# A change to a kernel

A Trainium2 kernel in raw Bass. Each change is traced through the code before it is run; then its result is given, and at the end why.

## The inputs

From the reference program:

~~~python
D_MODEL = 1024
BATCH = 1
SEQ = 256
DEPTH = 2
HEAD_DIM = 64
DIL_PAIRS = ((128, 1), (512, 4), (2048, 16))
N_DIL_GROUPS = len(DIL_PAIRS)
DIL_HEADS_PER_GROUP = 4
DIL_HEADS = N_DIL_GROUPS * DIL_HEADS_PER_GROUP
SB_HEADS = 4
DIL_WIDTH = DIL_HEADS * HEAD_DIM
SB_WIDTH = SB_HEADS * HEAD_DIM
DIL_OUT_WIDTH = DIL_HEADS_PER_GROUP * HEAD_DIM
N_BRANCHES = 2
IN_COLS = 3 * DIL_WIDTH + 3 * SB_WIDTH + N_BRANCHES * D_MODEL
D_FF = 2816
CONV_WIDTH = 3
ROPE_THETA = 500000.0
ROPE_DIM = HEAD_DIM // 4
Q_BLOCK = 128
NORM_EPS = 1e-5
MAX_POS_OFFSET = 4096
MASK_VALUE = -1e30
DEPTH_2 = 1
D_MIX = D_MODEL
GDN_WIDTH = D_MIX // 2
GDN_HEAD_DIM = 128
GDN_HEADS = GDN_WIDTH // GDN_HEAD_DIM
GDN_CHUNK = 64
LRU_WIDTH = D_MIX - GDN_WIDTH
LRU_BLOCKS = 8
LRU_BLOCK_DIM = LRU_WIDTH // LRU_BLOCKS
LRU_C = 8.0
CONV_WIDTH_2 = 4
D_FF_2 = 4 * D_MODEL
EPS = 1e-6
SPLIT_SIZES = (3 * GDN_WIDTH, GDN_WIDTH, GDN_HEADS, GDN_HEADS, LRU_WIDTH, LRU_WIDTH)
IN_COLS_2 = sum(SPLIT_SIZES)
def setup_inputs(seed=0):
    out = dict(first_inputs(seed))
    for name, value in second_inputs(seed + 1).items():
        if name != "x":
            out[name + "_2"] = value
    return out
def setup_inputs(seed=0):
    import zlib
    import numpy as np
    out = dict(_drawn_inputs(seed))
    spreads = {}
    factors = {'conv_b': 3.338,
     'norm_mix_w_2': 3.584,
     'gdn_norm_w_2': 18.183,
     'lru_conv_b_2': 10.263,
     'lru_gate_a_b_2': 200.0,
     'lru_gate_x_b_2': 64.0,
     'norm_mlp_w_2': 11.406,
     'final_norm_w_2': 21.888}
    for name, (base, spread) in spreads.items():
        noise = np.random.default_rng([zlib.crc32(name.encode()), seed]).standard_normal(out[name].shape)
        drawn = base * np.exp(spread * noise) if base else spread * noise
        out[name] = __import__('jax').numpy.asarray(drawn.astype(out[name].dtype))
    for name, factor in factors.items():
        out[name] = (out[name] * factor).astype(out[name].dtype)
    return out
~~~

## The kernel

This version passes the check below. Parts that the changes do not touch are left out, as marked.

~~~python
from contextlib import ExitStack
import numpy as np
import concourse.bass as bass
from concourse import mybir
F32 = mybir.dt.float32
F32R = mybir.dt.float32r
I32 = mybir.dt.int32
ACT = mybir.ActivationFunctionType
ALU = mybir.AluOpType
P = 128
T = 256
NB = T // P
D = 1024
KD = D // P
DEPTH = 2
# ... lines 16 to 25 left out
FF_TILES = FF // P
# ... lines 27 to 30 left out
GH = 4
# ... lines 32 to 64 left out
BANK_SC, BANK_T, BANK_O = 3, 5, 7
Y_ORDER = ((0, 0), (0, 1), (1, 0), (1, 1))
Y_BANKS = (BANK_SC, BANK_SC + 1, BANK_T + 1, BANK_O)
# ... lines 68 to 145 left out
def lru_blocks(a):
    out = np.zeros((P, 2, LT, P), np.float32)
    for n, name in enumerate(("lru_gate_a_w_2", "lru_gate_x_w_2")):
# ... lines 149 to 152 left out
class Slab:
    def __init__(self, n, stage, src, chunks, cols, index):
        self.n, self.stage, self.src, self.chunks, self.cols, self.index = n, stage, src, chunks, cols, index
        self.tiles = []
        self.freed = None
class Plan:
    def __init__(self, w):
# ... lines 160 to 165 left out
        for l in range(DEPTH):
# ... lines 167 to 179 left out
            for half, (f0, n) in enumerate(PARTS1):
# ... lines 181 to 195 left out
        for half, r in (("lru", GH * P), ("gdn", 0)):
            for c in range(4):
                self.add((2, "out", half), w["w_out_2"][0][r:r + LT * P, 256 * c:256 * c + 256], "xs")
        for half, (f0, n) in enumerate(PARTS2):
# ... lines 200 to 205 left out
            for p in range(n // 2):
                r = (f0 + 2 * p) * P
                self.add((2, "down", half), w["w_ff2_2"][0][r:r + 2 * P, :], None)
                self.slabs[-1].freed = ("y_piece", p + 1)
# ... lines 210 to 223 left out
        index = len(self.stages.setdefault(stage, []))
# ... lines 225 to 247 left out
    def place(self):
        self.banks, self.at = [], []
        room = 0
        for t, kind in enumerate(self.kinds):
# ... lines 252 to 268 left out
    def due(self, name, value):
        fresh = value > self.covered.get(name, 0)
        if fresh:
            self.covered[name] = value
        return fresh
# ... lines 274 to 279 left out
SEMS = [
# ... lines 281 to 283 left out
    "x_turned", "x_tile", "square", "sq_added", "xg_full", "xg_hi", "xg_lo", "stat_sum", "var", "rs_guess", "rstd", "rtok_sum", "rtok",
# ... lines 285 to 287 left out
    "hid_hi", "hid_lo",
    "gate_raw", "gate", "ya_gated", "yb_gated", "mixed",
    "a_tile", "a_tap", "a_conv", "a_silu", "a_scaled", "h_tile", "r_tile", "r_square",
    "c_tile", "c_tap", "c_conv", "c_silu", "b_rows", "b_turned", "ba_tile", "lg_tile", "z_tile", "z_silu",
    "d_cum", "d_rows", "d_sum", "d_spread", "d_turned", "d_kk", "d_x0", "d_ax", "d_x", "d_xt", "d_new", "d_state", "d_pred",
    "d_out", "e_beta", "e_rate", "e_shift", "e_log", "e_decay", "e_cum", "e_last", "e_edec", "e_ecum", "e_erow",
# ... lines 294 to 300 stand in the diff
    plan = Plan(w)
    with ExitStack() as ctx:
        S = {n: ctx.enter_context(nc.semaphore(n)) for n in SEMS}
        def sb(name, cols, dt=F32):
            return ctx.enter_context(nc.sbuf_tensor("sb_" + name, [P, cols], dt))[:, :]
        raw = sb("raw", SLOTS * SLAB)
        w_hi = sb("w_hi", SLOTS * SLAB, F32R)
        w_lo = sb("w_lo", SLOTS * SLAB, F32R)
        xt = sb("xt", KD * T)
        xg_hi = sb("xg_hi", KD * T, F32R)
# ... lines 311 to 321 left out
        psum = ctx.enter_context(nc.psum_tensor("psum", [P, 8, 512], F32))
        def C(name, a=0, b=None):
            at, n = CONST_COLS[name]
            return cst[:, at + a:at + (n if b is None else b)]
# ... lines 326 to 336 left out
        def tl(buf, i, n=T):
            return buf[:, i * n:(i + 1) * n]
# ... lines 339 to 371 left out
        gain_rows, y_out = scratch[:, 0:D], scratch[:, D:3 * D]
# ... lines 373 to 376 left out
        def part(buf, s):
            i = s.n % SLOTS
            return buf[:, i * SLAB:i * SLAB + s.chunks * s.cols]
# ... lines 380 to 394 left out
        def xg_parts(i):
            return tl(xg_hi, i), tl(xg_lo, i)
        def hid_parts(first=0):
            return lambda i: (hid_hi(first + i), hid_lo(first + i))
        def by_chunk(buf, s):
            return part(buf, s).rearrange("p (k c) -> p k c", k=s.chunks)
# ... lines 401 to 416 left out
        Y_VAR, Y_GUESS, Y_TMP, Y_RS = (sm(4 + NB * i, NB) for i in range(4))
# ... lines 418 to 454 left out
        def _(eng):
            q = Count()
            eng.dma_start(cst[:, 0:EARLY], consts_d[:, 0:EARLY]).then_inc(S["load_consts"], 16)
            for s in plan.slabs:
                if s.n >= SLOTS:
                    name, value = plan.slabs[s.n - SLOTS].low
                    if q.due(name, value):
                        eng.wait_ge(S[name], value)
                eng.dma_start(by_chunk(raw, s), s.src.rearrange("(k p) c -> p k c", p=P))\
                    .then_inc(S[f"slab_in{s.n % SLOTS}"], 16)
                if s.n == 0:
                    eng.dma_start(par, params_d).then_inc(S["load_params"], 16)
                    for n in range(4):
                        cols = slice(n * 2 * P, (n + 1) * 2 * P)
                        eng.dma_start(x_in.rearrange("p (b d) -> p b d", b=NB)[:, :, cols],
                                      w["x"][0].rearrange("(b p) d -> p b d", p=P)[:, :, cols]).then_inc(S[f"load_x{n}"], 16)
                if s.n == 2:
                    eng.dma_start(COS.bitcast(I32), w["positions"].to_broadcast([P, T])).then_inc(S["load_pos"], 16)
                    eng.dma_start(cst[:, EARLY:], consts_d[:, EARLY:]).then_inc(S["load_rest"], 16)
                if s.stage == (2, "in") and s.index == 3:
                    if q.due("q_tile", 12 * DEPTH):
                        eng.wait_ge(S["q_tile"], 12 * DEPTH)
                    eng.dma_start(l_w, lru_d).then_inc(S["load_lru"], 16)
                if s.stage == (2, "up", 0) and s.index == 3:
                    if q.due("x_tile", KD + 24 * DEPTH + 2 * KD):
                        eng.wait_ge(S["x_tile"], KD + 24 * DEPTH + 2 * KD)
                    if q.due("hid_lo", LO_BEFORE_MLP):
                        eng.wait_ge(S["hid_lo"], LO_BEFORE_MLP)
# ... lines 483 to 490 stand in the diff
        @block.tensor
        def _(pe):
            q = Count()
            def mul(ps, lhsT, rhs, start=True, stop=True):
                return nc.tensor.matmul(ps, lhsT, rhs, start=start, stop=stop, skip_group_check=True)
            def sides(s, t, j):
                c = slice(j * P, j * P + P)
                ps = main_bank(t)[0:s.cols, :] if s.kind == "ba" else main_bank(t)
                return ps, c, lambda a: by_parity(a)[:, j, :] if s.kind == "vd" else a[:, c]
            def main_tile(s, t, j, act, base, k0=0, first=True, last=True, middle=None, chunks=None):
# ... lines 501 to 512 stand in the diff
                if first and chunks[0] == 0 and half == 0 and bank >= RING:
                    for before in plan.banks[bank - RING]:
                        for name, value in plan.readers[before]:
                            if q.due(name, value):
                                pe.wait_ge(S[name], value)
# ... lines 518 to 521 left out
                for k in chunks:
                    if q.due(act[1], base + k0 + k + 1):
                        pe.wait_ge(S[act[1]], base + k0 + k + 1)
                    if middle and k == 3 * s.chunks // 4:
                        middle()
                    starts = first and k == 0
# ... lines 528 to 538 left out
            def low_tile(s, t, j, act, k0=0, last=True, chunks=None):
                chunks = chunks or range(s.chunks)
                name, value = s.low
                if q.due(name, value):
                    pe.wait_ge(S[name], value)
                lo = by_chunk(w_lo, s)
                ps, c, mine = sides(s, t, j)
                for k in chunks:
                    ends = last and k == s.chunks - 1
                    if plan.kinds[t] in plan.WIDE:
                        mm = mul(ps, lo[:, k, c], hid_hi(act[2] + k0 + k), False, ends)
                        continue
                    ah, al = act[0](k0 + k)
                    if s.kind in ("v", "vd"):
                        mm = mul(ps, mine(ah), lo[:, k, :], False, ends)
                    else:
                        mm = mul(ps, lo[:, k, :] if s.kind == "ba" else lo[:, k, c], ah, False, ends)
                if last and chunks[-1] == s.chunks - 1:
                    mm.then_inc(S["main_tile"], 1)
                return mm
            def slab_two(s, act, base, between, amid=lambda i: None):
                for j, t in enumerate(s.tiles):
                    main_tile(s, t, j, act, base, middle=lambda: amid(2 * s.index + j))
                    between(2 * s.index + j)
            def down(stage, base, n):
                for s in plan.stages[stage]:
                    last = s.index % 2 == 1
                    tiles = s.tiles if last else plan.slabs[s.n + 1].tiles
                    for j, t in enumerate(tiles):
# ... lines 568 to 570 left out
            def stat(two=False):
                kinds = 2 if two else 1
                pe.wait_ge(S["sq_added"], q.next("sq_added", (KD - 1) * kinds))
                for n in range(kinds):
                    mul(psum[:, BANK_T + n, 0:T], C("ones"), SUMS[n]).then_inc(S["stat_sum"], 1)
# ... lines 576 to 616 left out
            for l in range(DEPTH):
# ... lines 618 to 653 left out
                def dil_a(pu):
# ... lines 655 to 660 left out
                    for g, (at, keys) in enumerate(((0, T), (T, P), (T + P, P))):
# ... lines 662 to 681 left out
                def dil_c(pu):
# ... lines 683 to 690 left out
                    for i, (g, kb) in enumerate(dil_blocks(qb)):
# ... lines 692 to 697 left out
                for s in plan.stages[(l, "in")]:
# ... lines 699 to 713 left out
                    def between(i):
                        if i == (0 if l else 2):
                            stat()
                        if i == (3 if l else 5):
                            token_factor(2 * l + 1, True)
                    if s.raw:
                        for j in range(2):
                            between(2 * s.index + j)
                    elif s.index == (0 if l else 1):
                        opening(s, xg, xg_base, between)
                    else:
                        slab_two(s, xg, xg_base, between)
# ... lines 726 to 739 left out
                for half, (f0, n) in enumerate(PARTS1):
                    for s in plan.stages[(l, "up", half)]:
                        if half or s.index:
                            slab_two(s, xg, xg_base, lambda i: None)
                        else:
                            opening(s, xg, xg_base, lambda i: None if i else stat())
# ... lines 746 to 773 left out
            def norm_sums(first, src, read):
                if q.due(*read):
                    pe.wait_ge(S[read[0]], read[1])
                for c in range(4):
                    if q.due("e_square", first + c + 1):
                        pe.wait_ge(S["e_square"], first + c + 1)
                    mul(psum[0:8, BANK_O, 0:T], C("pick", 7 - c, 15 - c), tl(src, c), c == 0, c == 3)\
                        .then_inc(S["d_sum"], 1)
            def spread(bank, rows):
                for n, c in enumerate(rows):
# ... lines 784 to 794 left out
            def turn_blocks(bank, src):
                for h in range(GH):
                    for half, rows in enumerate(HALVES):
# ... lines 798 to 803 left out
            def level_ax(lv):
                for b in range(NB):
                    if q.due("e_x", 2 * (lv - 1) + b + 1):
                        pe.wait_ge(S["e_x"], 2 * (lv - 1) + b + 1)
                    for h in range(GH):
# ... lines 809 to 812 left out
                        for half, rows in enumerate(HALVES):
# ... lines 814 to 816 left out
            def level_x(lv):
                for b in range(NB):
# ... lines 819 to 822 left out
                    for h in range(GH):
# ... lines 824 to 827 left out
                        for half, rows in enumerate(HALVES):
# ... lines 829 to 904 left out
                mm.then_inc(S["d_out"], 1)
            def spread_out():
                if q.due("e_rs", 1):
                    pe.wait_ge(S["e_rs"], 1)
                spread(BANK_SC, (0, 1))
# ... lines 910 to 915 stand in the diff
                        if i == 18:
                            turn_x(5)
                            level_ax(6)
                        else:
                            turn_x(i // 3 * 2 - 7)
                            level_ax(i // 3 * 2 - 6)
                    if i in (13, 16):
                        level_x(i // 3 * 2 - 6)
                    if i == 13:
                        norm_sums(0, sq, ("e_kdec", 1))
# ... lines 926 to 933 stand in the diff
                        decay_rows()
                    if i == 7:
                        products_k()
                    if i == 9:
                        first_x(0)
                    if i == 10:
                        level_ax(1)
                    if i in (11, 14, 17):
                        level_x(i // 3 * 2 - 5)
                    if i in (13, 16):
                        turn_x(i // 3 * 2 - 6)
                        level_ax(i // 3 * 2 - 5)
                    if i in (13, 14):
                        products_q(i - 13)
                    if 15 <= i < 19:
                        gate_logits(i - 15)
                    if i == 19:
                        turn_x(6)
                    if i in (19, 20):
                        turn_v(i - 19)
                    if i == 20:
                        new_first()
                    if i == 21:
                        state_behind()
                    if i == 22:
                        predicted()
                    if i == 23:
                        new_second()
                    if i == 24:
                        rule_out()
                    if i == 25:
                        norm_sums(4, o_square, ("e_vtok", 2))
                if s.kind == "ba":
                    for chunks in (range(0, KD - 3), range(KD - 3, KD)):
                        main_tile(s, s.tiles[0], 0, xg, xg_base, chunks=chunks)
                    between(0)
                else:
                    slab_two(s, xg, xg_base, between, amid)
            xg_base += KD
            def residual():
                if q.due("x_tile", X_TOTAL):
                    pe.wait_ge(S["x_tile"], X_TOTAL)
                for n, (b, half) in enumerate(Y_ORDER):
                    for i in range(4):
                        nc.tensor.matmul(psum[:, Y_BANKS[n], i * P:i * P + P], tl(xt, 4 * half + i)[:, b * P:b * P + P],
                                         C("ident"), start=i == 0, stop=False, is_transpose=True, skip_group_check=True)
            def by_token(s, b):
# ... lines 981 to 985 left out
                for half in range(2):
                    c = slice(512 * half, 512 * half + 512)
                    ps = psum[:, Y_BANKS[NB * b + half], :]
                    for k in range(2):
# ... lines 990 to 992 left out
                        ends = s is plan.stages[(2, "down", LAST)][-1] and k == 1
# ... lines 994 to 996 left out
                    if ends:
                        mm.then_inc(S["y_sum"], 1)
                return mm
            for s in plan.stages[(2, "out", "lru")]:
                if s.index == 0:
                    for chunks in (range(0, 2), range(2, LT)):
                        for j, t in enumerate(s.tiles):
                            main_tile(s, t, j, (hid_parts(GH), "hid_lo", GH), hid_base, chunks=chunks)
# ... lines 1005 to 1010 left out
            for half, (f0, n) in enumerate(PARTS2):
                def between(i):
                    if i == half == 0:
                        stat()
                    if i == 4 and half == LAST:
                        residual()
                for s in plan.stages[(2, "up", half)]:
                    if half or s.index:
                        slab_two(s, xg, xg_base, between)
                    else:
                        opening(s, xg, xg_base, between)
# ... lines 1022 to 1025 left out
            for s in pieces[:-2]:
                for b in range(NB):
                    mm = by_token(s, b)
                mm.then_inc(S["y_piece"], 1)
# ... lines 1030 to 1033 left out
        def _(act):
# ... lines 1035 to 1038 left out
            def f(out_, in_, func, **kw):
                return nc.scalar.activation(out_, in_, func, **kw)
            def split(n):
# ... lines 1042 to 1051 left out
                f(part(w_hi, s), part(raw, s), ACT.Copy).then_inc(S["split_hi"], 1)
# ... lines 1053 to 1057 left out
            def square_room(m, kinds=1, n=0):
# ... lines 1059 to 1064 left out
                    if n == kinds - 1:
                        q.next("sq_added", adds)
                        q.next("stat_sum", sums)
                if m >= 2:
                    if q.due("sq_added", q.taken["sq_added"] - adds + kinds * (max(m - 2, 1) - 1) + n + 1):
# ... lines 1070 to 1080 stand in the diff
                f(GUESS, VAR, ACT.Ln).then_inc(S["act_step"], q.one("act_step"))
                act.wait_ge(S["act_step"], q.sent["act_step"])
                f(GUESS, GUESS, ACT.Exp, scale=-0.5).then_inc(S["rs_guess"], 1)
            def hid_high(i, src):
                f(hid_hi(i), src, ACT.Copy).then_inc(S["hid_hi"], 1)
            def first_square(m):
                f(tl(sq, m % 4), tl(xt, m), ACT.Square).then_inc(S["square"], 1)
# ... lines 1088 to 1090 left out
            for m in range(KD):
                if q.due("x_tile", m + 1):
                    act.wait_ge(S["x_tile"], m + 1)
                f(tl(xg_full, m), tl(xt, m), ACT.Copy, scale=col("norm_mix0", m)).then_inc(S["xg_full"], q.one("xg_full"))
# ... lines 1095 to 1099 left out
                for i in range(2 * m - 10, 2 * m - 8 if m < KD - 1 else KD):
                    if i >= 0:
                        act.wait_ge(S["xg_full"], i + 1)
                        f(tl(xg_hi, i), tl(xg_full, i), ACT.Copy).then_inc(S["xg_hi"], 1)
# ... lines 1104 to 1110 left out
            for l in range(DEPTH):
                guess()
                slabs = plan.stages[(l, "in")]
                for s in slabs:
                    tick = s.index - TICK0
                    def sb_tick(h):
# ... lines 1117 to 1123 left out
                        f(log, log, ACT.Exp, scale=-1.0).then_inc(S["act_step"], q.one("act_step"))
# ... lines 1125 to 1130 left out
                    def dil_turned(u):
                        if q.due("dil_turned", 8 * l + u + 1):
                            act.wait_ge(S["dil_turned"], 8 * l + u + 1)
                        f(pT_of(u), psum[:, BANK_T + u % 2, :], ACT.Copy).then_inc(S["dil_pT"], 1)
                    def dil_exp(u):
                        if q.due("dil_masked", 8 * l + u + 1):
                            act.wait_ge(S["dil_masked"], 8 * l + u + 1)
                        f(prob_of(u), prob_of(u), ACT.Exp, scale=-1.0,
                                 bias=dil_bias[:, u:u + 1], accum_out=dil_den[:, u:u + 1]).then_inc(S["dil_exp"], 1)
                    def take(s):
                        if s.kind in ("v", "vd"):
                            first = 0 if s.kind == "v" else NB
                            for j, t in enumerate(s.tiles):
# ... lines 1144 to 1148 left out
                                f(tl(v_tok, j, 1024)[:, v0:v0 + T], main_bank(t), ACT.Copy,
                                  scale=rtok[:, first + j:first + j + 1]).then_inc(S["v_tile"], 1)
# ... lines 1151 to 1169 left out
                    if tick <= 0:
                        take(s)
                        split(s.n + SLOTS)
                        if l == 0 and s.index == 1:
# ... lines 1174 to 1176 left out
                            f(COS, SINR, ACT.Sin, scale=0.5).then_inc(S["sine"], 1)
# ... lines 1178 to 1184 left out
                for i in range(2):
                    f(by_parity(hid_hi(10 + i)), parted(tl(psum[:, BANK_O, :], i)), ACT.Copy).then_inc(S["hid_hi"], 1)
                sbr, sa = plan.stages[(l, "proj")]
                for n, (kind, m) in enumerate(PROJ_ORDER):
# ... lines 1189 to 1206 left out
                for half, (f0, n) in enumerate(PARTS1):
                    for s in plan.stages[(l, "up", half)]:
# ... lines 1209 to 1211 left out
                        for j in range(2):
                            i = f0 + s.index // 2 * 2 + j
                            r = i % 4
                            if s.kind == "fa":
# ... lines 1216 to 1218 left out
                                f(tl(y_conv, r), tl(AB, r, T + 2)[:, 2:], ACT.Identity,
                                         scale=col(f"conv_w{l}", 2 * FF_TILES + i), bias=col(f"conv_b{l}", i))\
# ... lines 1221 to 1251 left out
            def soft_log(dst, src):
                f(dst, src, ACT.Abs).then_inc(S["act_step"], q.one("act_step"))
                act.wait_ge(S["act_step"], q.sent["act_step"])
                f(dst, dst, ACT.Exp, scale=-1.0).then_inc(S["act_step"], q.one("act_step"))
# ... lines 1256 to 1262 left out
            def row_guess():
# ... lines 1264 to 1266 left out
                f(N_GUESS, N_GUESS, ACT.Exp, scale=-0.5).then_inc(S["e_guess"], 1)
# ... lines 1268 to 1275 left out
            def v_token(b):
# ... lines 1277 to 1280 left out
                for h in range(GH):
                    ins = f(tl(v_tk, GH * b + h, P), psum[:, BANK_O, h * P:h * P + P], ACT.Copy,
                            scale=k_norm[:, GH * b + h:GH * b + h + 1])
                ins.then_inc(S["e_vtok"], 1)
            def new_values(b, dst):
# ... lines 1286 to 1289 left out
                for h in range(GH):
                    ins = f(tl(dst, h, P), psum[:, BANK_SC, h * P:h * P + P], ACT.Copy,
                            scale=k_gain[:, GH * b + h:GH * b + h + 1])
                ins.then_inc(S["e_new"], 1)
            def turned_x(lv):
                for b in range(NB):
# ... lines 1296 to 1299 left out
                    if lv == LEVELS - 1:
                        f(whole[HALVES[0], :, HALVES[1]], turned_[HALVES[0]], ACT.Copy).then_inc(S["e_xt"], 1)
                    elif lv == LEVELS - 2:
                        f(whole[HALVES[0], :, HALVES[0]], turned_[HALVES[0]], ACT.Copy)
                        f(whole[HALVES[1], :, HALVES[1]], turned_[HALVES[1]], ACT.Copy).then_inc(S["e_xt"], 1)
                    else:
                        f(tl(XC, b), psum[:, pair(b)[1], 0:T], ACT.Copy).then_inc(S["e_xt"], 1)
            def tap(s):
                act.wait_ge(S["c_tile"], q.next("c_tile", 2))
                for j, t in enumerate(s.tiles):
                    c = s.conv + j
                    lru = c >= 12
                    f(main_bank(t), tl(cbuf, c % 4, T + 3)[:, 3:],
                      ACT.Identity, scale=col("lru_conv", 3 * LT + c - 12) if lru else col("gdn_conv", 36 + c),
                      bias=col("lru_conv_b", c - 12) if lru else zero_col).then_inc(S["c_tap"], 1)
            def silu(s):
                if q.due("c_conv", 2 * s.index):
                    act.wait_ge(S["c_conv"], 2 * s.index)
                for j, t in enumerate(s.tiles):
                    f(tl(qkv, s.conv + j), main_bank(t), ACT.Silu).then_inc(S["c_silu"], 1)
            guess()
            for s in plan.stages[(2, "in")]:
# ... lines 1322 to 1326 left out
                if n == 1:
                    if q.due("ba_tile", 1):
                        act.wait_ge(S["ba_tile"], 1)
                    f(beta.rearrange("p (b c) -> p b c", b=NB), ba_v[:, :, 0:4], ACT.Exp, scale=-1.0).then_inc(S["e_beta"], 1)
# ... lines 1331 to 1353 left out
                    f(GUESS, GUESS, ACT.Exp, scale=-0.5).then_inc(S["rs_guess"], 1)
# ... lines 1355 to 1362 left out
                if n == 4:
                    for b in range(NB):
                        if q.due("d_x0", b + 1):
                            act.wait_ge(S["d_x0"], b + 1)
                        f(tl(XX, b), psum[:, pair(b)[0], 0:T], ACT.Copy).then_inc(S["e_x"], 1)
# ... lines 1368 to 1370 left out
                if n == 5:
# ... lines 1372 to 1376 left out
                    f(k_guess, k_guess, ACT.Exp, scale=-0.5).then_inc(S["e_kguess"], 1)
# ... lines 1378 to 1409 left out
                if n == 10:
# ... lines 1411 to 1417 left out
                    for t in range(LT):
                        f(l_a[t], tl(l_r, t), ACT.Exp, scale=l_rate[:, t:t + 1]).then_inc(S["l_decay"], q.one("l_decay"))
                    if q.due("d_state", 1):
                        act.wait_ge(S["d_state"], 1)
                    f(state, psum[:, BANK_SC + 1, :], ACT.Copy).then_inc(S["e_state"], 1)
                    if q.due("d_xt", last_level):
                        act.wait_ge(S["d_xt"], last_level)
                    for t in range(LT):
                        f(tl(l_t, t), tl(l_r, t), ACT.Tanh, scale=l_rate[:, t:t + 1]).then_inc(S["l_tanh"], q.one("l_tanh"))
# ... lines 1427 to 1431 left out
                if n == 11:
# ... lines 1433 to 1441 left out
                    f(l_scan, l_scan, ACT.Tanh, scale=GELU_C).then_inc(S["l_gelu"], 1)
                    if q.due("l_minus", 1):
                        act.wait_ge(S["l_minus"], 1)
                    f(l_t, l_t, ACT.Sqrt, scale=-1.0).then_inc(S["l_root"], 1)
# ... lines 1446 to 1477 left out
            for half, (f0, n) in enumerate(PARTS2):
# ... lines 1479 to 1490 left out
            for b in range(NB):
                for half in range(2):
                    act.wait_ge(S["y_sum"], NB * b + half + 1)
                    f(tl(sq, half, 512), psum[:, Y_BANKS[NB * b + half], :], ACT.Square, scale=D ** -0.5,
                      accum_out=Y_SUM[half][:, b:b + 1]).then_inc(S["y_square"], 1)
                act.wait_ge(S["y_var"], b + 1)
# ... lines 1497 to 1502 stand in the diff
            v = nc.vector
            def stt(out_, a, scalar, b, op0, op1):
                return v.scalar_tensor_tensor(out=out_, in0=a, scalar=scalar, in1=b, op0=op0, op1=op1)
            def split(n):
                if n >= len(plan.slabs) or plan.slabs[n].low[0] != "split_lo":
# ... lines 1508 to 1513 left out
            def x_low(m, gain):
                dve.wait_ge(S["xg_hi"], q.next("xg_hi"))
                stt(tl(xg_lo, m), tl(xt, m), gain(m), tl(xg_hi, m).bitcast(F32), ALU.mult, ALU.subtract)\
                    .then_inc(S["xg_lo"], 1)
            def x_add(m, t):
                if q.due("main_tile", paired(t)):
                    dve.wait_ge(S["main_tile"], paired(t))
                if plan.kinds[t] == "xs":
                    v.tensor_tensor(tl(xt, m), tl(xt, m), main_bank(t), ALU.add).then_inc(S["x_tile"], 1)
                    return
                bank = whole_bank(t)
                v.tensor_tensor(tl(xt, m), tl(xt, m), bank[:, 0:T], ALU.add).then_inc(S["dve_step"], q.one("dve_step"))
                dve.wait_ge(S["dve_step"], q.sent["dve_step"])
                v.tensor_tensor(tl(xt, m), tl(xt, m), bank[:, T:2 * T], ALU.add).then_inc(S["x_tile"], 1)
            def x_stage(slabs, gain, ahead=2, x_first=False):
                for s in slabs:
                    for j, t in enumerate(s.tiles):
                        m = t - first_tile(slabs)
                        x_add(m, t)
                        if gain and len(slabs) == 4 and s is slabs[2] and j and not x_first:
                            split(slabs[1].n + SLOTS)
                        if gain and m:
                            x_low(m - 1, gain)
                    if not gain:
                        split(s.n + SLOTS)
                    elif s is slabs[-1]:
                        x_low(KD - 1, gain)
# ... lines 1541 to 1545 left out
                    elif s is not slabs[-2] and not (len(slabs) == 4 and s.index == 1):
# ... lines 1547 to 1549 left out
            def newton(var, guess_, tmp, dst, signal):
                v.tensor_tensor(tmp, guess_, guess_, ALU.mult).then_inc(S["dve_step"], q.one("dve_step"))
                dve.wait_ge(S["dve_step"], q.sent["dve_step"])
                stt(tmp, tmp, -0.5, var, ALU.mult, ALU.mult).then_inc(S["dve_step"], q.one("dve_step"))
                dve.wait_ge(S["dve_step"], q.sent["dve_step"])
                stt(dst, tmp, 1.5, guess_, ALU.add, ALU.mult).then_inc(S[signal], q.one(signal))
# ... lines 1556 to 1573 left out
            def angles():
# ... lines 1575 to 1587 left out
                for c in TWO_PI:
                    stt(COSR, SIN, -c, COSR, ALU.mult, ALU.add).then_inc(S["dve_step"], q.one("dve_step"))
# ... lines 1590 to 1605 left out
            for m in range(KD):
                if q.due("x_turned", m + 1):
                    dve.wait_ge(S["x_turned"], m + 1)
                v.tensor_copy(tl(xt, m), turned(m)).then_inc(S["x_tile"], 1)
                if 4 <= m < 7:
                    add_square(m - 3)
            for m in range(KD):
                dve.wait_ge(S["xg_hi"], q.next("xg_hi"))
                v.tensor_tensor(tl(xg_lo, m), tl(xg_full, m), tl(xg_hi, m).bitcast(F32), ALU.subtract).then_inc(S["xg_lo"], 1)
# ... lines 1615 to 1623 left out
            for l in range(DEPTH):
                def sb_loss(h):
# ... lines 1626 to 1628 left out
                    stt(loss, psum[:, BANK_SC + h % 2, 0:384], 0.0, log_of(h), ALU.max, ALU.add)\
# ... lines 1630 to 1634 left out
                def sb_min(h):
                    if q.due("sb_exponent", 4 * l + h + 1):
                        dve.wait_ge(S["sb_exponent"], 4 * l + h + 1)
                    stt(attn_of(h), psum[:, BANK_SC + h % 2, 0:384], 0.0, C("sb_mask"), ALU.min, ALU.add)\
# ... lines 1639 to 1654 left out
                for s in slabs:
                    tick = s.index - TICK0
                    def take(s):
                        for j, t in enumerate(s.tiles):
                            i = 2 * s.index + j
                            ps = main_bank(t)
                            if s.kind == "s":
                                if q.due("main_tile", paired(t)):
                                    dve.wait_ge(S["main_tile"], paired(t))
                                stt(tl(s_t, i), ps, HEAD ** -0.5 if i < 2 else 1.0, RSTD, ALU.mult, ALU.mult)\
# ... lines 1665 to 1722 left out
                for n, (kind, m) in enumerate(PROJ_ORDER):
# ... lines 1724 to 1747 left out
                for half, (f0, n) in enumerate(PARTS1):
                    for s in plan.stages[(l, "up", half)]:
# ... lines 1750 to 1757 left out
                        for j, t in enumerate(s.tiles):
# ... lines 1759 to 1767 left out
                        for j in range(2):
                            i = f0 + s.index // 2 * 2 + j
                            r = i % 4
                            if s.kind == "fa":
                                dve.wait_ge(S["a_tap"], q.next("a_tap"))
                                dve.wait_ge(S["dve_step"], q.sent["dve_step"])
                                for tap in (1, 0):
                                    ins = stt(tl(y_conv, r), tl(AB, r, T + 2)[:, tap:tap + T],
# ... lines 1776 to 1786 left out
                    gain = None
                    if last:
                        gain = (lambda m: col(f"norm_mix{l + 1}", m)) if l < DEPTH - 1 else (lambda m: gfg2[:, m:m + 1])
                    x_stage(plan.stages[(l, "down", half)], gain, 1 if last and l == DEPTH - 1 else 2)
# ... lines 1791 to 1798 left out
            stt(VAR, psum[:, BANK_T + 1, 0:T], 1.0 / D, TMP, ALU.mult, ALU.add).then_inc(S["var"], q.one("var"))
# ... lines 1800 to 1824 left out
            def convolve(s):
                dve.wait_ge(S["c_tap"], q.next("c_tap", 2))
                for j, t in enumerate(s.tiles):
# ... lines 1828 to 1831 left out
                    for tap in (2, 1, 0):
                        g = col("lru_conv", tap * LT + c - 12) if lru else col("gdn_conv", tap * 12 + c)
                        ins = stt(tl(lru_x, c - 12) if lru and not tap else dst, tl(cbuf, c % 4, T + 3)[:, tap:tap + T], g, dst,
# ... lines 1835 to 1845 left out
            def row_var():
# ... lines 1847 to 1849 left out
                stt(N_VAR, psum[0:8, BANK_O, 0:T], 1.0 / P, N_VAR, ALU.mult, ALU.add).then_inc(S["e_var"], 1)
# ... lines 1851 to 1853 left out
            def key_gain():
# ... lines 1855 to 1866 left out
                stt(k_gain, beta, 1.0, k_norm2, ALU.add, ALU.mult).then_inc(S["dve_step"], q.one("dve_step"))
# ... lines 1868 to 1876 left out
            def log_decay():
                if q.due("e_log", 1):
                    dve.wait_ge(S["e_log"], 1)
                stt(decay, shift, 0.0, logs, ALU.max, ALU.add).then_inc(S["dve_step"], q.one("dve_step"))
# ... lines 1881 to 1883 left out
                stt(decay.rearrange("p (b c) -> p b c", b=NB), decay.rearrange("p (b c) -> p b c", b=NB), -1.0,
# ... lines 1885 to 1894 left out
            def differences():
# ... lines 1896 to 1903 left out
                for b in range(NB):
                    if b and q.due("e_erow", 1):
                        dve.wait_ge(S["e_erow"], 1)
                    for h in range(GH):
                        ins = stt(mat(MM, b, h), psum[:, pair(b)[1], h * P:h * P + P], cum[:, 4 * b + h:4 * b + h + 1],
                                  C("sb_mask", 0, P), ALU.subtract, ALU.add)
                    ins.then_inc(S["e_diff"], 1)
            def matrix_a():
                for b in range(NB):
# ... lines 1913 to 1916 left out
                    for h in range(GH):
                        ins = stt(mat(AT, b, h), psum[:, pair(b)[0], h * P:h * P + P], k_gain[:, GH * b + h:GH * b + h + 1],
# ... lines 1919 to 1935 left out
            def level_mask(lv):
                for b in range(NB):
                    dve.wait_ge(S["d_ax"], q.next("d_ax"))
                    if q.due("e_masked", NB):
                        dve.wait_ge(S["e_masked"], NB)
                    if lv == LEVELS - 1:
                        v.tensor_scalar(kept(b)[HALVES[1], :], psum[HALVES[1], pair(b)[0], 0:T], -1.0, None, ALU.mult)\
                            .then_inc(S["e_mm"], 1)
                        continue
                    v.tensor_tensor(heads(kept(b)[:, 0:P], 32), heads(psum[:, pair(b)[0], 0:P], 32),
                                    C(f"neg_level{lv}").unsqueeze(1).to_broadcast([P, GH, 32]), ALU.mult)\
                        .then_inc(S["e_mm"], 1)
# ... lines 1948 to 1973 left out
            def second_rest():
# ... lines 1975 to 1982 left out
                for h in range(GH):
                    ins = stt(tl(r_tok, h, P), psum[:, BANK_T, h * P:h * P + P], ecum[:, h:h + 1],
                              tl(v_tk, GH + h, P), ALU.mult, ALU.add)
                ins.then_inc(S["e_r"], 1)
            def final_gain(first, count):
                for m in range(first, first + count):
                    stt(tl(xt, m), tl(xt, m), col("norm_final", m), RSTD2, ALU.mult, ALU.mult)\
# ... lines 1990 to 1997 left out
            def one_minus():
                if q.due("l_square", LT):
                    dve.wait_ge(S["l_square"], LT)
                stt(l_t, l_r, 1.0, l_t, ALU.add, ALU.mult).then_inc(S["l_minus"], 1)
            def unit_out():
                if q.due("l_gelu", 1):
                    dve.wait_ge(S["l_gelu"], 1)
                stt(l_scan, l_scan, 1.0, lru_g, ALU.add, ALU.mult).then_inc(S["dve_step"], q.one("dve_step"))
# ... lines 2006 to 2012 left out
                for t in range(LT + 2):
# ... lines 2014 to 2016 left out
                    if 1 <= t <= LT:
                        dve.wait_ge(S["dve_step"], scanned + t)
                        stt(tl(l_scan, t - 1), tl(l_scan, t - 1), 0.5, tl(l_r, t - 1), ALU.mult, ALU.mult)\
# ... lines 2020 to 2024 left out
            for s in slabs:
# ... lines 2026 to 2039 left out
                if n == 4:
                    convolve(slabs[3])
                    level_mask(1)
                    split(slabs[3].n + SLOTS)
                    continue
                if n == 5:
# ... lines 2046 to 2050 left out
                    level_mask(2)
                    convolve(s)
                    continue
                if n == 6:
                    level_add(2)
                    query_eps()
                    split(slabs[4].n + SLOTS)
                if n == 7:
# ... lines 2059 to 2068 stand in the diff
                    second_rest()
                    split(slabs[10].n + SLOTS)
                    one_minus()
                    gelu_cubic()
                if n == 12:
                    unit_out()
# ... lines 2075 to 2091 left out
                if n == 6:
                    level_mask(3)
# ... lines 2094 to 2099 left out
                    dve.wait_ge(S["rs_guess"], q.next("rs_guess"))
                    newton(RSTD2, GUESS, TMP, RSTD2, "dve_step")
                    level_add(4)
                    split(slabs[6].n + SLOTS)
                if n == 8:
# ... lines 2105 to 2110 stand in the diff
                    split(s.n + SLOTS)
            slabs = plan.stages[(2, "out", "lru")]
            for s in slabs:
                n = s.index
                x_add(2 * n, s.tiles[0])
                if n != 2:
                    x_add(2 * n + 1, s.tiles[1])
                if n == 0:
# ... lines 2119 to 2123 left out
                    for h in range(GH):
                        stt(tl(z_t, h), psum[:, BANK_T + h // 2, (h % 2) * T:(h % 2) * T + T], col("gdn_norm"), tl(z_t, h),
# ... lines 2126 to 2142 left out
            for half, (f0, n) in enumerate(PARTS2):
                for s in plan.stages[(2, "up", half)]:
                    for j, t in enumerate(s.tiles):
# ... lines 2146 to 2150 left out
                        stt(tl(y_conv, i % 4), main_bank(t), 0.0, RSTD, ALU.max, ALU.mult)\
# ... lines 2152 to 2156 left out
                if half < LAST:
                    x_stage(plan.stages[(2, "down", half)], None)
            for s in plan.stages[(2, "down", LAST)]:
                split(s.n + SLOTS)
            if q.due("load_rows", 16):
# ... lines 2162 to 2176 stand in the diff
            g = nc.gpsimd
            def split(stage, first=0, end=None):
                for s in plan.stages[stage][first:end]:
                    if s.low[0] == "pool_lo":
                        if q.due("split_hi", s.n + 1 - RAWS):
# ... lines 2182 to 2269 left out
~~~

## The check

Each version is built for the chip and then run in the instruction-level simulator with its race detector on. The run must end, and the outputs must be finite and agree with the reference within bounds. A version can fail by a data race, a semaphore race, a deadlock, NaN or inf, wrong values, a read of memory that it has not written, or a refusal by the build. The simulator fills memory that was never written with NaN and refuses most reads of bytes that still belong to an earlier tile.

## Change 1, to the kernel above

~~~diff
--- before.py
+++ after.py
@@ -294,7 +294,7 @@
     "e_diff", "e_exp", "e_masked", "e_ksum", "e_kvar", "e_kguess", "e_nk", "e_gain", "e_square", "e_qeps", "e_var", "e_guess", "e_rs", "e_vtok", "e_kdec", "e_r", "e_qdec",
     "e_at", "e_xt0", "e_x", "e_mm", "e_xt", "e_new", "e_state", "e_og", "e_h",
     "l_log", "l_rate", "l_logits", "l_gates", "l_square", "l_gsquare", "l_gated", "l_decay", "l_tanh", "l_minus", "l_root", "l_cubic", "l_gelu", "l_h",
-    "y_piece", "y_sum", "y_square", "y_var", "y_guess", "y_rs", "y_tile",
+    "y_piece", "y_sum", "y_square", "y_var", "y_guess", "y_rs", "y_gained", "y_early", "y_tile",
     "dve_step", "act_step", "pool_step",
 ]
 def build(nc, w, consts_d, params_d, lru_d, out):
@@ -483,8 +483,7 @@
                     eng.dma_start(gain_rows, w["final_norm_w_2"].unsqueeze(0).to_broadcast([P, D]))\
                         .then_inc(S["load_rows"], 16)
             for n, (b, half) in enumerate(Y_ORDER):
-                if q.due("y_tile", n + 1):
-                    eng.wait_ge(S["y_tile"], n + 1)
+                eng.wait_ge(S["y_tile" if half else "y_early"], b + 1)
                 eng.dma_start(out[0, b * P:(b + 1) * P, half * 512:(half + 1) * 512],
                               tl(y_out, n, 512)).then_inc(S["stored"], 16)
             eng.wait_ge(S["stored"], 16 * len(Y_ORDER))
@@ -501,12 +500,14 @@
                 high_tile(s, t, j, act, base, k0, first, middle, chunks)
                 return low_tile(s, t, j, act, k0, last, chunks)
             def opening(s, act, base, between):
-                for chunks in (range(0, KD - 3), range(KD - 3, KD)):
+                first, rest = range(0, KD - 3), range(KD - 3, KD)
+                for chunks in (first, rest):
                     for j, t in enumerate(s.tiles):
                         high_tile(s, t, j, act, base, chunks=chunks)
-                for j, t in enumerate(s.tiles):
-                    low_tile(s, t, j, act)
-                    between(2 * s.index + j)
+                    for j, t in enumerate(s.tiles):
+                        low_tile(s, t, j, act, chunks=chunks)
+                        if chunks is rest:
+                            between(2 * s.index + j)
             def high_tile(s, t, j, act, base, k0=0, first=True, middle=None, chunks=None):
                 chunks = chunks or range(s.chunks)
                 bank, half = plan.at[t]
@@ -910,6 +911,8 @@
                 spread(BANK_SC + 1, (2, 3)).then_inc(S["d_spread"], 1)
             for s in plan.stages[(2, "in")]:
                 def amid(i):
+                    if i == 2:
+                        stat(True)
                     if i == 10:
                         first_x(1)
                     if i in (12, 15, 18):
@@ -926,8 +929,6 @@
                     if i == 19:
                         level_x(6)
                 def between(i):
-                    if i == 0:
-                        stat(True)
                     if i == 3:
                         turn_b()
                     if i == 4:
@@ -1070,11 +1071,14 @@
                         act.wait_ge(S["sq_added"], q.taken["sq_added"] - adds + kinds * (max(m - 2, 1) - 1) + n + 1)
             def prep(m, gain, square_gain=None):
                 act.wait_ge(S["x_tile"], q.next("x_tile"))
+                if square_gain:
+                    f(tl(xg_hi, m), tl(xt, m), ACT.Copy, scale=gain(m)).then_inc(S["xg_hi"], 1)
                 for n in range(2 if square_gain else 1):
                     square_room(m, 2 if square_gain else 1, n)
                     kw = {} if n == 0 else {"scale": square_gain(m)}
                     f(tl(sq, 2 * n + m % 2), tl(xt, m), ACT.Square, **kw).then_inc(S["square"], 1)
-                f(tl(xg_hi, m), tl(xt, m), ACT.Copy, scale=gain(m)).then_inc(S["xg_hi"], 1)
+                if not square_gain:
+                    f(tl(xg_hi, m), tl(xt, m), ACT.Copy, scale=gain(m)).then_inc(S["xg_hi"], 1)
             def guess():
                 act.preload_act_table_set(LOGEXP)
                 act.wait_ge(S["var"], q.next("var"))
@@ -1497,6 +1501,9 @@
                 f(Y_GUESS[:, b:b + 1], Y_VAR[:, b:b + 1], ACT.Ln).then_inc(S["act_step"], q.one("act_step"))
                 act.wait_ge(S["act_step"], q.sent["act_step"])
                 f(Y_GUESS[:, b:b + 1], Y_GUESS[:, b:b + 1], ACT.Exp, scale=-0.5).then_inc(S["y_guess"], 1)
+                act.wait_ge(S["y_gained"], b + 1)
+                act.wait_ge(S["y_rs"], b + 1)
+                f(tl(y_out, NB * b, 512), tl(y_out, NB * b, 512), ACT.Copy, scale=Y_RS[:, b:b + 1]).then_inc(S["y_early"], 1)
         @block.vector
         def _(dve):
             q = Count()
@@ -2059,10 +2066,7 @@
                     attend(1)
                     level_mask(4)
                     decayed_q()
-                if n == 8:
-                    level_mask(5)
                 if n == 9:
-                    level_mask(6)
                     unit_rate()
                     level_add(6)
                 if n == 11:
@@ -2105,6 +2109,8 @@
                     level_add(5)
                 if s.kind in ("conv", "lconv"):
                     convolve(s)
+                if n in (7, 8):
+                    level_mask(n - 2)
                 if n in (9, 10):
                     final_gain(4 * (n - 9), 4)
                 if n != 10:
@@ -2162,15 +2168,17 @@
                 dve.wait_ge(S["load_rows"], 16)
             for b in range(NB):
                 one = slice(b, b + 1)
+                n = NB * b
+                dve.wait_ge(S["y_square"], n + 1)
+                v.tensor_tensor(tl(y_out, n, 512), psum[:, Y_BANKS[n], :], tl(gain_rows, 0, 512), ALU.mult)\
+                    .then_inc(S["y_gained"], 1)
                 dve.wait_ge(S["y_square"], NB * b + NB)
                 stt(Y_VAR[:, one], Y_SUM[0][:, one], EPS2, Y_SUM[1][:, one], ALU.add, ALU.add).then_inc(S["y_var"], 1)
                 dve.wait_ge(S["y_guess"], b + 1)
                 newton(Y_VAR[:, one], Y_GUESS[:, one], Y_TMP[:, one], Y_RS[:, one], "y_rs")
                 dve.wait_ge(S["y_rs"], q.sent["y_rs"])
-                for half in range(2):
-                    n = NB * b + half
-                    stt(tl(y_out, n, 512), psum[:, Y_BANKS[n], :], Y_RS[:, one], tl(gain_rows, half, 512),
-                        ALU.mult, ALU.mult).then_inc(S["y_tile"], 1)
+                stt(tl(y_out, n + 1, 512), psum[:, Y_BANKS[n + 1], :], Y_RS[:, one], tl(gain_rows, 1, 512),
+                    ALU.mult, ALU.mult).then_inc(S["y_tile"], 1)
         @block.gpsimd
         def _(pool):
             q = Count()
~~~

### Trace

1. The hunks, in order.
- H1: adds semaphores `y_gained`, `y_early`.
- H2: the store of `tl(y_out, n, 512)` now waits on `y_tile` (half 1) or `y_early` (half 0) at `b + 1`.
- H3: `opening` runs high and low tiles per chunk group. Touches `main_bank(t)`, `main_tile`, `s.low`.
- H4, H5: `stat(True)` moves from `between(0)` to `amid(2)`. Touches `sq_added`, `stat_sum`, banks 5 and 6.
- H6: in `prep`, the `xg_hi` copy goes before the squares when `square_gain` is set.
- H7: ScalarE scales `tl(y_out, 2b, 512)` in place by `Y_RS`, after `y_gained` and `y_rs`, and raises `y_early`.
- H8, H9: `level_mask(5)` and `level_mask(6)` move from the heads of trips 8 and 9 to the tails of trips 7 and 8. Touches `d_ax`, `e_mm`.
- H10: VectorE splits the final scaling. Touches `Y_BANKS` = (3, 4, 6, 7), `y_out`, `y_square`, `y_gained`, `y_tile`.

2. Final counts (H2, H7, H10). `y_square` rises once per (b, half): 1, 2, then 3, 4. `y_gained`, `y_early` and `y_tile` each rise once per b, from one engine each, to 2. Stores: n=0 waits `y_early`≥1, n=1 `y_tile`≥1, n=2 `y_early`≥2, n=3 `y_tile`≥2. Each value names the last writer of that slice. `stored` still reaches 64. Does `y_rs` ≥ b+1 mean the b-th `newton`? The printed increments of `y_rs` come only from `newton(..., "y_rs")` in this loop, and `q.sent["y_rs"]` is 1, then 2. It matches.

3. Cycle in the tail? For b=0: ScalarE squares bank 3 (`y_square`=1) and bank 4 (=2), then waits `y_var`≥1. VectorE waits `y_square`≥1, writes slice 0, waits ≥2, raises `y_var`. ScalarE raises `y_guess`, then waits `y_gained`≥1 (already issued) and `y_rs`≥1. VectorE's `newton` needs only `y_guess`≥1. ScalarE then copies and goes on to b=1; VectorE waits `y_square`≥3, which ScalarE gives after its copy. b=1 repeats with 3, 4 and 2. Every wait has a producer that is not behind it.

4. Bank conflicts in the tail. The Trainium skill, "PSUM — Partial Sum Buffer", states that two engines on one bank and quadrant collide even when both read. The new VectorE read of bank 3 follows `dve.wait_ge(S["y_square"], n + 1)`, raised on ScalarE's read of that bank, which itself waited `y_sum`≥1. ScalarE is then on bank 4. VectorE reads bank 4 only after `y_square`≥2. For b=1 the pair is 6 and 7 with waits 3 and 4. While VectorE reads bank 4, ScalarE works in SBUF or on bank 6. The banks stay apart.

5. First writes to `y_out`. Slice 0 is now first written after `y_square`≥1, before after `y_rs`. `y_out` is `scratch[:, D:3 * D]`; could it overlap `tl(sq, 1, 512)`, which ScalarE writes at that time? `sq` and `scratch` are defined in left-out lines; they appear as separate names, and nothing printed aliases them. `gain_rows` is covered by the `load_rows` wait just above. The in-place copy reads slice 2b after `y_gained` and `Y_RS[:, b]` after `y_rs`. Operands: one PSUM input for `tensor_tensor`; a Copy with a `[P,1]` fp32 scale on SBUF. Values: (psum·gain)·rs against (psum·rs)·gain, a rounding difference. The new copy's neighbours on ScalarE are the Exp on `Y_GUESS` and a Square into `sq`: other bytes.

6. `opening` (H3). KD=8: `first`=0..4, `rest`=5..7. New order: high t0, high t1, low t0, low t1 over 0..4, then the same over 5..7. `starts = first and k == 0` fires only in the first group, and before any low matmul, as in the old order. So the set of matmuls between the starts and the end is the same, all with `start=False`; only the order of fp32 adds changes. `ends` needs k=7, and `main_tile` rises only when `chunks[-1] == s.chunks - 1`: once per tile, t0 then t1. `between` is called after each final low tile, as before.

7. The `s.low` wait now comes before the waits for `xg_lo` chunks 5 to 7. Can VectorE raise `split_lo` only after work that needs TensorE to go on? In `x_stage`, `split` of later slabs sits among `x_add` and `x_low`, which wait on `main_tile` of the previous stage, already issued, and on `xg_hi`. Previously the same wait came after the high tiles only, which raise no printed semaphore. Moving a wait ahead of instructions that signal nothing printed adds no cycle. The body of `high_tile`, lines 528 to 538, is left out.

8. `stat(True)` (H4, H5). The `ba` slab calls `between(0)`; the next slab, index 1, gives i=2 and 3. `amid(2)` runs at k = 3·8//4 = 6 of its first tile, so the move delays `stat` by part of one high tile. It writes banks 5 and 6 with its own start; `first_x(1)` and the other `amid` work already interleave, and banks 3 to 7 are not ring tiles by `BANK_SC, BANK_T, BANK_O = 3, 5, 7`. `q.next("sq_added", 14)` is taken in the same sequence. Waits passed before it now: the ring readers of that tile and its weight split. If a ring reader or the split of slab 1 needed `stat_sum`, TensorE would stall. Ring readers concern tiles of the previous down stage (`x_tile`), and the split of slab 1 is issued before `guess()`. The plan lines are left out. `turn_b` at `between(3)` still follows `stat`.

9. `prep` (H6). `xg_hi` tile m is written after `x_tile`, now before `square_room`. Did `square_room` order this write against old readers of `xg_hi`? Those are the up matmuls on TensorE. `x_tile` here follows `x_add`, which waits on `main_tile` of a down tile, issued later. The Trainium skill, "TensorE: Matmul & The Clock Gate", states that matmuls complete in program order, so the readers are done. VectorE's earlier `x_low` read of tile m fed `xg_lo`, which TensorE waited for. Counts of `xg_hi` and `square` are unchanged.

10. `level_mask` (H8, H9). Trip 7: `level_mask(4)` at the head, `level_add(4)` in the tail, then `convolve`, then `level_mask(5)`. Trip 8: `level_add(5)`, `convolve`, `level_mask(6)`. The `d_ax` order 4, 5, 6 holds, and each mask still follows the add of the level before. Each mask waits on `d_ax` itself. The move skips `split(s.n + SLOTS)` and the head of the next trip. Does TensorE need that split first? `level_ax(5)` is in `between(16)` (16//3·2−5 = 5), `level_ax(6)` in `amid(18)`. With n = index, `level_mask(5)` at the tail of trip 7 needs tile 16, of slab 8, whose split came from an earlier trip when SLOTS>1. `level_mask(6)` at the tail of trip 8 needs the high part of tile 18, slab 9, before its low wait. Tile 18 may need ring readers: earlier tiles, whose `convolve` precedes the mask. The definition of n, `RING`, SLOTS and lines 2026 to 2039 are left out; `level_mask(3)` at the tail of trip 6 shows levels are lagged the same way: `level_ax(3)` at i=13.

11. Correction to step 10. Level 3 needs i=13, inside slab 6, so it does not show the lag; levels 5 and 6 look one slab ahead. If tile 16 waited on a reader that VectorE issues at the head of trip 8, a cycle would form. Tile 16's own reader comes later, and bank reuse points RING banks back, two tiles a bank. The printed lines show no such reader.

12. Weighing. No printed line gives a certain fault. The open risk is a stall at the moved `level_mask` or `stat`, resting on left-out lines. The riskiest new access is VectorE's early read of `psum[:, Y_BANKS[n], :]`, closed by `dve.wait_ge(S["y_square"], n + 1)`. The forecast is a pass.

Verdict before the run: it passes the check (chance of passing: 70 in 100).

### Result

The version passed the check. It also gave the right result on a Trainium2 chip.

## Why change 1 passed

A near version failed with a data race:

~~~text
PsumBankConflict: PSUM bank conflict (core 0): Activation READ(psum) and the earlier DVE READ(psum) both use PSUM bank 3, partitions 0-31, and nothing orders them: the earlier instruction is DVE instruction #1181 and engine Activation is only synchronized with DVE instructions through #1180.
Prior Instruction I-13349 : DVE TensorTensor wait:S[y_sum]>=1 out=[dt.float32@sb_scratch_set+1024:[[14976, 128], [1, 512]]] in=[dt.float32@psum_set+1536:[[4096, 128], [1, 512]], dt.float32@sb_scratch_set:[[14976, 128], [1, 512]]] op=AluOpType.mult  update:S[y_gained]++1
[cut]
~~~

From that version to this one (the hunks that bear on the fault; 4 others are left out):

~~~diff
--- before.py
+++ after.py
@@ -2171,9 +2169,8 @@
             for b in range(NB):
                 one = slice(b, b + 1)
-                for half in range(2):
-                    n = NB * b + half
-                    dve.wait_ge(S["y_sum"], n + 1)
-                    v.tensor_tensor(tl(y_out, n, 512), psum[:, Y_BANKS[n], :], tl(gain_rows, half, 512), ALU.mult)\
-                        .then_inc(S["y_gained"], 1)
+                n = NB * b
+                dve.wait_ge(S["y_square"], n + 1)
+                v.tensor_tensor(tl(y_out, n, 512), psum[:, Y_BANKS[n], :], tl(gain_rows, 0, 512), ALU.mult)\
+                    .then_inc(S["y_gained"], 1)
                 dve.wait_ge(S["y_square"], NB * b + NB)
                 stt(Y_VAR[:, one], Y_SUM[0][:, one], EPS2, Y_SUM[1][:, one], ALU.add, ALU.add).then_inc(S["y_var"], 1)
~~~

The most fragile place is VectorE's new early read of `psum[:, Y_BANKS[n], :]` in the final loop. ScalarE's Square reads the same bank once `y_sum` reaches `NB * b + half + 1`. The deciding rule comes from the Trainium skill, "PSUM — Partial Sum Buffer": two engines on one bank and quadrant at once collide even when both only read, and colliding readers mostly get wrong data. The message applies the same rule.

The near version guarded the read with `dve.wait_ge(S["y_sum"], n + 1)`. For n=0 that is the value ScalarE also waits for, so both engines are released onto bank 3 with nothing between them. The message fits: I-13349 waits `S[y_sum]>=1`, reads `psum_set+1536` (3·512, bank 3), writes `sb_scratch_set+1024` (slice 0 of `y_out`) and raises `y_gained`. The Activation read is not printed; it is likely the Square of b=0, half 0.

This version waits `dve.wait_ge(S["y_square"], n + 1)`, raised by the Square of that same bank: 1 for bank 3, 3 for bank 6. That Square waited on `y_sum`, so the one wait orders the read after both TensorE's write and ScalarE's read. Banks 4 and 7 are read only after `y_square` reaches 2 and 4, the wait that protected all four reads before the change.

The trace in hindsight. Step 4 decided it: the read-against-read rule, closed by `dve.wait_ge(S["y_square"], n + 1)`, the line the near version lacked. One remark was false: step 10's claim that `level_mask(3)` shows that "levels are lagged the same way". `level_ax(3)` at i=13 lies in slab 6, the trip of its mask, while `level_ax(5)` at i=16 lies in slab 8, one ahead of trip 7; step 11 corrected this. Two smaller slips went uncorrected. Step 4 says ScalarE is in SBUF or on bank 6 while VectorE reads bank 4, but nothing keeps it from already being on bank 7; the banks still differ. Step 10 says the split of slab 8 came from an earlier trip whenever SLOTS>1, but with SLOTS=2 it would be `split(slabs[6].n + SLOTS)`, printed beside `level_add(4)` in what step 10 reads as trip 7 itself, still ahead of the mask. Steps 5 (`sq` against `scratch`), 6 and 7 (the `high_tile` body), 8 (`ba` as slab 0, the ring banks), 10 and 11 (n, `RING`, SLOTS, two tiles a bank) rested on left-out lines. The run ended with no race reported, which settles the feared stalls at `stat` and `level_mask` and the aliasing doubt for the check.

To carry over. When a PSUM read is moved earlier so that VectorE and ScalarE work side by side, check that it waits on the other engine's read of that bank, not only on the matmul that filled it. Two engines released onto one bank by the same semaphore value are not ordered and can collide.
